# A change to a kernel

A Trainium2 kernel in raw Bass. Each change is traced through the code before it is run; then its result is given, and at the end why.

## The inputs

From the reference program:

~~~python
D_MODEL = 1024
BATCH = 1
SEQ = 256
DEPTH = 2
HEAD_DIM = 64
HEADS_PER_GROUP = 8
DILATION_GROUPS = ((128, 1), (512, 4), (2048, 16))
N_GROUPS = len(DILATION_GROUPS)
ATTN_WIDTH = N_GROUPS * HEADS_PER_GROUP * HEAD_DIM
ATTN_OUT_WIDTH = HEADS_PER_GROUP * HEAD_DIM
CONV_CH = D_MODEL
CONV_WIDTH = 31
D_FF = ((8 * D_MODEL // 3 + 255) // 256) * 256
IN_WIDTH = 3 * ATTN_WIDTH + 2 * CONV_CH + 2 * D_MODEL
ROPE_THETA = 10000.0
Q_BLOCK = 128
EPS = 1e-6
NEG = -1e30
MIX_WIDTH = D_MODEL
FOURIER_WIDTH = MIX_WIDTH // 2
N_HEADS = (MIX_WIDTH - FOURIER_WIDTH) // HEAD_DIM
N_KV_HEADS = 2
KV_GROUP = N_HEADS // N_KV_HEADS
WINDOW = 128
BLOCK = 128
D_FF_2 = 2816
CONV_WIDTH_2 = 3
Q_COLS = N_HEADS * HEAD_DIM
KV_COLS = N_KV_HEADS * HEAD_DIM
IN_COLS = FOURIER_WIDTH + Q_COLS + 2 * KV_COLS
_drawn_inputs = setup_inputs
def setup_inputs(seed=0):
    out = dict(first_inputs(seed))
    for name, value in second_inputs(seed + 1).items():
        if name != "x":
            out[name + "_2"] = value
    return out
def setup_inputs(seed=0):
    import zlib
    import numpy as np
    out = dict(_drawn_inputs(seed))
    spreads = {}
    factors = {'ffn1_norm': 3.976,
     'mix_norm': 4.738,
     'q_norm': 8.0,
     'k_norm': 8.0,
     'conv_ln_g': 3.813,
     'conv_ln_b': 3.227,
     'ffn2_norm': 4.735,
     'norm1_2': 3.7,
     'b_fourier_2': 3.787,
     'q_norm_2': 8.0,
     'k_norm_2': 8.0,
     'sink_2': 8.0,
     'g_fourier_out_2': 6.17,
     'g_attn_out_2': 5.374,
     'norm2_2': 5.554,
     'conv_b_2': 5.508}
    for name, (base, spread) in spreads.items():
        noise = np.random.default_rng([zlib.crc32(name.encode()), seed]).standard_normal(out[name].shape)
        drawn = base * np.exp(spread * noise) if base else spread * noise
        out[name] = __import__('jax').numpy.asarray(drawn.astype(out[name].dtype))
    for name, factor in factors.items():
        out[name] = (out[name] * factor).astype(out[name].dtype)
    return out
~~~

## The kernel

This version passes the check below. Parts that the changes do not touch are left out, as marked.

~~~python
import math
import numpy as np
import concourse.bass as bass
from concourse import mybir
F32 = mybir.dt.float32
F32R = mybir.dt.float32r
ALU = mybir.AluOpType
ACT = mybir.ActivationFunctionType
AX = mybir.AxisListType
P = 128
D = 1024
S = 256
KT = D // P
# ... lines 14 to 17 left out
HD = 64
HEADS = 8
GROUPS = 3
TAPS = 31
HALF = TAPS // 2
EPS = 1e-6
NEG = -1e30
TAPS_GLU, TAPS_QK, TAPS_V, TAPS_HEAD = 7, 6, 8, 16
SLOTS = 3
CW = 16 * P
UPW = 2 * HALF + S
OUT_BANKS = (6, 0, 1, 2)
OUT_BANKS2 = (0, 1, 2, 7)
QK_CHUNKS = 6
ROWS = 2 * QK_CHUNKS
# ... lines 33 to 35 left out
QK0 = GLU0 + 8
V0 = QK0 + 12
GATE0 = V0 + 2
# ... lines 39 to 52 left out
P1 = {}
P2 = {}
def _columns(table, spec):
    at = 0
# ... lines 57 to 60 left out
NP1 = _columns(P1, [("ffn1", 8), ("mix", 8), ("ffn2", 8), ("final", 8), ("glu_b", 16), ("qk_b", 24),
                    ("gate_b", 16), ("qk_g", 6), ("conv_w", 8 * TAPS), ("conv_b", 8), ("ln_g", 8),
# ... lines 63 to 65 left out
C = {}
NCONST = _columns(C, [("ident", P), ("ones", P), ("heads", P), ("rot", P), ("cos1", S), ("sin1", S),
                      ("cos2", S), ("sin2", S), ("eps", 1),
                      ("sums", 2 * HD - 2), ("mask1", 4 * S), ("mask2", 2 * S)])
# ... lines 70 to 73 left out
LN_BANK = 1
QK_ORDER = ((0, 0), (1, 0), (0, 2), (1, 2), (0, 4), (1, 4), (0, 1), (1, 1), (0, 3), (1, 3), (0, 5), (1, 5))
def qk_tile(i):
    of_k, c = QK_ORDER[i]
    return 2 * (QK_CHUNKS * of_k + c)
def qk_gain(i):
    of_k, c = QK_ORDER[i]
    return GROUPS * of_k + c // 2
# ... lines 82 to 88 stand in the diff
    return c in (B_K, B_V, B_SEQ, B_WO0 + 3, B_WO0 + 4)
class Count:
    def __init__(self, start):
        self.n = dict(start)
        self.loops = []
        self.followed = set()
    def at(self, name, ahead=0):
        v = self.n.get(name, 0) + ahead
        for reg, per in self.loops:
            if per.get(name, 0):
                v = reg * per[name] + v
        return v
    def up(self, name, k=1):
        self.n[name] = self.n.get(name, 0) + k
        self.followed.add(name)
# ... lines 104 to 106 left out
        before = dict(self.n), self.followed
# ... lines 108 to 110 left out
        before = dict(self.n), self.followed
# ... lines 112 to 116 left out
    def leave(self, before, times):
        _, per = self.loops.pop()
        before, outer = before
        wrong = {k: (self.n[k] - before.get(k, 0), per.get(k, 0)) for k in self.followed
                 if self.n[k] - before.get(k, 0) not in (0, per.get(k, 0))}
        assert not wrong, wrong
        self.followed = outer
        for k, v in per.items():
            self.n[k] = before.get(k, 0) + v * times
_FFN_LOOP = dict(hi=3, lo=3, pe=3, slot=3, load0=16, load1=16, load2=16, half=1, up=2, silu=2, prod=2,
                 hidhi=2, hid=2)
PER_FFN1 = dict(_FFN_LOOP)
PER_FFN2 = dict(_FFN_LOOP, tap0=2, conv3=2, link=2)
def _stream(chunks):
    return dict(hi=chunks, lo=chunks, pe=chunks, slot=chunks, load0=16 * chunks // 3,
                load1=16 * chunks // 3, load2=16 * chunks // 3)
def _ffns(n):
    return dict(half=n * (PAIRS - 1), up=n * JT, silu=n * JT, prod=n * JT, hidhi=n * JT, hid=n * JT,
# ... lines 135 to 141 stand in the diff
PER_LAYER2 = dict(
    _stream(CHUNKS2), **_ffns(1), x=8, sq=8, ssum=2, stat=2, std=2, h32=8, hhi=8, h=8, prm=1,
    z=3, zsq=3, qstat=2, qvar=2, qstd=2, qrstd=2, rot=3, rope=3, qbc=3, qk=3, v=1, s=4, nm=16, p=16, pn=8, pt=8, ptc=8,
    o=4, yc=4, asq=4, asum=1, astat=1, astd=1, uhi=2, uh=2, dft=1, ghi=4, g=4, seq=1, fhi=2, f=2, yf=2, fsum=1, fstat=1,
    fstd=1, mf=4, mixhi=4, mixh=4, wo=1, tap0=JT, conv3=JT, link=1 + 2 * 2 + 3 + 1 + 8 + 2 + 1 + 2 + 1 + 1 + JT)
# ... lines 147 to 153 stand in the diff
             "yf", "fsum", "fstat", "fstd", "mf", "wo")
def build(nc, d):
    sem = {n: nc.alloc_semaphore("s_" + n) for n in Semaphores.NAMES}
    load = [nc.alloc_semaphore(f"s_load{i}") for i in range(SLOTS)]
    state = {"at": -(-nc.sbuf_base // 64) * 64}
    def sb(name, shape, dt, at=None):
        size = int(np.prod(shape[1:])) * 4
        if at is None:
            at = state["at"]
            state["at"] += -(-size // 64) * 64
        return nc.alloc_sbuf_tensor_at(name, shape, dt, offset=at)
# ... lines 165 to 171 left out
    const = sb("const", [P, C["mask1"]], F32)
    eps = const[:, C["eps"]:C["eps"] + 1]
# ... lines 174 to 178 left out
    qk_bg = sb("qk_bg", [P, 4 * QK_CHUNKS], F32)
    gate_hb = sb("gate_hb", [P, 16], F32)
    std = sb("std", [P, 2, S], F32)
    rstd = sb("rstd", [P, 2, S], F32)
    small = sb("small", [P, 96], F32)
    at_a = state["at"]
    qk = sb("qk", [P, 24, S], F32)
# ... lines 186 to 195 left out
    at_u = state["at"]
    upad = sb("upad", [P, KT, UPW], F32)
    n_hi = sb("n_hi", [P, KT, S], F32R, at_u)
    n_lo = sb("n_lo", [P, KT, S], F32R, at_u + KT * S * 4)
    yt_hi = sb("yt_hi", [P, 4, S], F32R, at_u)
    yt_lo = sb("yt_lo", [P, 4, S], F32R, at_u + 4096)
    cv = sb("cv", [P, KT, S], F32)
    gate = sb("gate", [P, 16, S], F32)
    bv = sb("bv", [P, GROUPS * 512], F32, at_u + (KT * UPW + KT * S) * 4)
    spread = sb("spread", [P, 2 * ROWS * HD], F32, at_u + (KT * UPW + KT * S) * 4 + 10240)
    at_t = state["at"]
    z = sb("z", [P, 2, S], F32)
    zsq = sb("zsq", [P, 2, S], F32)
    state["at"] += 4096
# ... lines 210 to 218 stand in the diff
    pt_sb = sb("pt_sb", [P, 2, 4, P], F32, at_t + 4096)
    sgm = sb("sgm", [P, 2, S], F32, at_t)
    f_hi = sb("f_hi", [P, 4, S], F32R, at_a)
    f_lo = sb("f_lo", [P, 4, S], F32R, at_a + 4096)
    qk2 = sb("qk2", [P, 5, S], F32, at_a + 8192)
    v2 = sb("v2", [P, 2, P], F32, at_a + 13312)
    epsv = sb("epsv", [P, S], F32, at_a + 14336)
    pt2 = sb("pt2", [P, 2, 4, P], F32, at_a + 16384)
# ... lines 227 to 230 left out
    p2 = sb("p2", [P, 2, 2, 2, S + 4], F32, at_t + 2048)
    zsq2 = sb("zsq2", [P, 2, S], F32, at_t)
    ub = sb("ub", [P, 2, 2, S + 2], F32, at_a)
    c3 = sb("c3", [P, 2, 2, S], F32, at_a + 6144)
    g_hi = sb("g_hi", [P, 2, 2, 512], F32R, at_u)
    g_lo = sb("g_lo", [P, 2, 2, 512], F32R, at_u + 8192)
    yf = sb("yf", [P, 4, S], F32, at_u + 16384)
    ysq = sb("ysq", [P, 4, S], F32, at_u + 20480)
    spread2 = sb("spread2", [P, 2, 3 * P], F32, at_u + 24576)
    assert at_u + 28672 <= at_t
    psum = nc.alloc_psum_tensor("bank", [P, 8, 512], F32)
    bank = [psum[:, i, :] for i in range(8)]
    ident = const[:, C["ident"]:C["ident"] + P]
    ones = const[:, C["ones"]:C["ones"] + P]
    heads = const[:, C["heads"]:C["heads"] + P]
    rot = const[:, C["rot"]:C["rot"] + P]
    nmx, den, rden, _, nsink = (small[:, 16 * i:16 * i + 16] for i in range(5))
    def col(table, name, i=0):
        return prm[:, table[name] + i:table[name] + i + 1]
# ... lines 250 to 252 left out
        return t.rearrange("p (i e) -> p e i", e=2)
    def evens_first(t):
        return t.rearrange("p (e i) -> p e i", e=2)
    def sp_program(sp):
        cnt = Count({})
        def chunk(c, src, half):
            sp.wait_ge(sem["lo"], cnt.up("lo"))
            w = CW // 2 if half else CW
# ... lines 261 to 272 stand in the diff
                for k in range(3):
                    chunk(cb + k, stream[i * 3 + (layer * chunks + cb + k)], False)
                cnt.leave(before, PAIRS)
        def first_stream(stream):
            sp.wait_ge(sem["lo"], cnt.up("lo"))
            sp.dma_start(raw[:, 0, 0:CW // 2], stream[0][:, 0:CW // 2]).then_inc(sem["load0a"], 16)
            sp.dma_start(raw[:, 0, CW // 2:CW], stream[0][:, CW // 2:CW]).then_inc(load[0], 16)
            for k in range(1, 3):
                chunk(k, stream[k], False)
            with sp.Fori(0, PAIRS - 1) as i:
# ... lines 283 to 286 left out
        for l in range(L):
# ... lines 288 to 292 left out
            sp.dma_start(bv[:, :], d["bv"][l]).then_inc(sem["bv"], 16)
            if l == 0:
                sp.dma_start(mask_f[:, :, :].rearrange("p a b -> p (a b)"), d["const"][:, C["mask1"]:C["mask2"]])\
                    .then_inc(sem["mask1"], 16)
            sp.dma_start(spread[:, :], d["spread"]).then_inc(sem["bv"], 16)
            for c in range(VA0, FFN2_0):
                chunk(c, d["w1"][l * CHUNKS1 + c], half_chunk_1(c))
                i = c - QK0 - 5
                if 0 <= i < 2 * QK_CHUNKS:
                    turn_halves(i)
            ffn_stream(l, d["w1"], FFN2_0, CHUNKS1)
            cnt.end(layer, dict(lo=CHUNKS1, zg=2 * QK_CHUNKS, rope=2 * QK_CHUNKS))
        for l in range(L):
            layer = cnt.begin()
            chunk(0, d["w2"][l * CHUNKS2], half_chunk_2(0))
            if l == 0:
                sp.dma_start(mask2[:, :, :].rearrange("p a b -> p (a b)"), d["const"][:, C["mask2"]:NCONST])\
                    .then_inc(sem["mask2"], 16)
                halves = d["spread"].rearrange("p (j c) -> p j c", j=2)
                sp.dma_start(spread2[:, :, :], halves[:, :, 0:3 * P]).then_inc(sem["spread2"], 16)
# ... lines 313 to 318 left out
    def pe_program(pe):
        cnt = Count(dict(lo=SLOTS))
# ... lines 321 to 326 left out
        def take(name, k=1):
            pe.wait_ge(sem[name], cnt.up(name, k))
        def tile(part, c, i, n=P):
            return part[:, c % SLOTS, i * P:i * P + n]
        def gates_and_values(t):
            c, out = GATE0 + t, bank[GATE_BANKS[t % 2]]
            take("lo")
            late = late_spread_at(t)
# ... lines 335 to 341 stand in the diff
                               h_hi[:, k, :], h_lo[:, k, :], start=(k == 0 and j == 0))
            last.then_inc(sem["pe"], 1)
        def pairs(c, out, k0, nk, a_hi, a_lo, start, ready=None, stat_after=None, by_halves=False):
            if by_halves:
                pe.wait_ge(sem["lo0a"], 1)
            else:
                take("lo")
            for k in range(nk):
# ... lines 350 to 366 left out
        def spare_products(n):
            for _ in range(n):
                mm(bank[6][:, 0:S], ones, const[:, C["cos1"]:C["cos1"] + S], start=True, stop=True)
        def summed_stat():
            take("ssum")
            pe.wait_ge(sem["const"], 16)
# ... lines 373 to 376 left out
        def down(c, first=False):
            take("lo")
            for k in range(2):
# ... lines 380 to 382 left out
                last.then_inc(sem["half" if k == 0 else "pe"], 1)
# ... lines 384 to 422 left out
        def qk_tail1(i):
            if 1 <= i <= 2 * QK_CHUNKS:
                take("z")
                m = (i - 1) % QK_CHUNKS
                if i - 1 == QK_CHUNKS:
                    pe.wait_ge(sem["qstd"], cnt.at("qstd", 1))
                w = C["sums"] + HD - 2 - 2 * m
                for j in range(2):
                    last = mm(bank[7][j * HD:(j + 1) * HD, 0:S], const[:, w:w + HD], zgsq[:, j, :], start=(m == 0),
                              stop=(m == QK_CHUNKS - 1), skip_group_check=True)
                last.then_inc(sem["qstat"], 1)
            for c in spread_at(i):
                if c == 0:
                    take("qrstd")
                if c >= 2:
                    pe.wait_ge(sem["qk"], first["qk"] + c - 1)
                for j in range(2):
                    half = slice(j * HD, (j + 1) * HD)
                    at = j * ROWS * HD + c * P
                    last = mm(bank[3 + 2 * (c % 2) + j][:, 0:S], spread[half, at:at + P], rstd[half, 0, :],
                              start=True, stop=True)
                last.then_inc(sem["qbc"], 1)
        def late_spread(c):
            if c == QK_CHUNKS:
                take("qrstd")
            pe.wait_ge(sem["qk"], first["qk"] + c)
            for j in range(2):
                at = j * ROWS * HD + (c - QK_CHUNKS) * P
                last = mm(bank[LN_BANK][:, j * S:(j + 1) * S], spread[:, at:at + P], rstd[:, 1, :], start=True, stop=True)
            last.then_inc(sem["qbc"], 1)
        def score_pair(u):
# ... lines 454 to 457 left out
            for g in range(GROUPS):
                n = S if g == 0 else P
                cols = slice(0, S) if g == 0 else slice(qt * P, (qt + 1) * P)
                for e in range(2):
                    r = slice(e * HD, (e + 1) * HD)
                    last = mm(bank[3 + e][:, at:at + n], qk[r, 4 * g + hp, qt * P:(qt + 1) * P],
                              qk[r, 12 + 4 * g + hp, cols], start=(g == 0), stop=True, skip_group_check=True)
# ... lines 465 to 476 left out
        def value_pair(u):
# ... lines 478 to 481 left out
            for b, (g, kt) in enumerate(((0, 0), (0, 1), (1, qt), (2, qt))):
                for e in range(2):
                    v = g * 512 + (2 * hp + e) * HD
                    last = mm(bank[Y_BANK][e * HD:(e + 1) * HD, qt * P:(qt + 1) * P], v_sb[:, kt, v:v + HD],
# ... lines 486 to 505 left out
        def layer1(l):
            first["qk"] = cnt.at("qk")
# ... lines 508 to 522 left out
            pe.wait_ge(sem["bv"], cnt.up("bv", 32))
# ... lines 524 to 533 left out
            pe.wait_ge(sem["qk"], first["qk"] + QK_CHUNKS)
            score_pair(0)
            for t in range(8):
                if t == 0:
                    take("v")
                if t >= 2:
                    pe.wait_ge(sem["gate"], cnt.at("gate", t - 1))
                gates_and_values(t)
                transpose_pair(t)
                if t == 3:
                    pe.wait_ge(sem["qk"], first["qk"] + 2 * QK_CHUNKS)
# ... lines 545 to 611 left out
        def head_stats(i):
            take("zsq")
            if i == 2:
                pe.wait_ge(sem["qvar"], cnt.at("qvar", 1))
# ... lines 616 to 619 left out
            if i:
                last.then_inc(sem["qstat"], 1)
        def turned(i):
            take("z")
            if i:
                pe.wait_ge(sem["rope"], first["rope"] + i)
            width = S if i == 0 else 2 * S
            at = 0 if i == 0 else 2 * i - 1
            mm(bank[6][:, 0:width], rot, zz[:, at:at + width // S, :], start=True, stop=True).then_inc(sem["rot"], 1)
        def head_norms(i):
# ... lines 630 to 634 left out
            last.then_inc(sem["qbc"], 1)
        def scores2(h):
            if h in (0, 2):
                pe.wait_ge(sem["qk"], first["qk"] + 2 + h // 2)
# ... lines 639 to 655 left out
        def values2(h):
            pe.wait_ge(sem["ptc"], cnt.at("ptc", 2 * h + 2))
            if h == 0:
                take("v")
                pe.wait_ge(sem["rope"], first["rope"] + 3)
# ... lines 661 to 827 left out
    def act_program(act):
        cnt = Count(dict(pe=SLOTS))
        now = {"x": x, "wide": sq}
        fn = nc.scalar.activation
        def take(name, k=1):
            act.wait_ge(sem[name], cnt.up(name, k))
        def split(c, half=False):
            s = c % SLOTS
            w = CW // 2 if half else CW
            act.wait_ge(load[s], cnt.up(f"load{s}", 16))
            act.wait_ge(sem["pe"], cnt.up("slot"))
            fn(hi[:, s, 0:w], raw[:, s, 0:w], ACT.Copy).then_inc(sem["hi"], 1)
        def load_sqrt():
            act.wait_ge(sem["const"], 16)
            fn(small[:, 90:91], eps, ACT.Sqrt)
        def final_norm():
# ... lines 844 to 847 left out
            act.wait_ge(sem["const"], 16)
            take("stat")
            fn(std[:, 0, :], bank[7][:, 0:S], ACT.Sqrt, scale=1.0 / D, bias=eps).then_inc(sem["std"], 1)
# ... lines 851 to 859 left out
        def projection(c0, half):
            for m in range(KT):
                split(c0 + m + 2, half(c0 + m + 2))
# ... lines 863 to 866 left out
        def scaled_std():
            load_sqrt()
            take("stat")
            fn(std[:, 0, :], bank[7][:, 0:S], ACT.Sqrt, scale=1.0 / D, bias=eps).then_inc(sem["std"], 1)
# ... lines 871 to 881 left out
        def ffn1(cb):
# ... lines 883 to 891 left out
            with act.Fori(0, PAIRS - 2) as i:
# ... lines 893 to 897 left out
                take("half")
# ... lines 899 to 913 left out
            split(c + 5)
            cnt.up("half")
            cnt.up("pe", 4)
        def qk_step1(i):
            take("pe")
            if i < 2 * QK_CHUNKS:
                src = bank[(QK0 + i) % 3]
                if i >= 3:
# ... lines 922 to 928 stand in the diff
                take("qstat")
            if i in (QK_CHUNKS, 2 * QK_CHUNKS):
                fn(std[:, 0, :], bank[7][:, 0:S], ACT.Sqrt, scale=1.0 / HD, bias=eps).then_inc(sem["qstd"], 1)
            if i < 2 * QK_CHUNKS:
                for j in range(2):
                    last = fn(zgsq[:, j, :], src[:, j * S:(j + 1) * S], ACT.Square, bias=col(P1, "qk_b", qk_tile(i) + j))
                last.then_inc(sem["z"], 1)
        def exps_pair(u):
            for e in range(2):
                take("nm")
                i = 2 * u + e
                fn(p_sb[:, e, :], p_sb[:, e, :], ACT.Exp, scale=-1.0, bias=nmx[:, i:i + 1],
                   accum_out=den[:, i:i + 1]).then_inc(sem["p"], 1)
        def normed_pair(u):
            take("rd")
            for e in range(2):
                i = 2 * u + e
                fn(p_sb[:, e, :], p_sb[:, e, :], ACT.Copy, scale=rden[:, i:i + 1]).then_inc(sem["pn"], 1)
# ... lines 947 to 953 left out
        def first_high(half):
            cols = slice(half * CW // 2, (half + 1) * CW // 2)
            if half == 0:
# ... lines 957 to 959 left out
            fn(hi[:, 0, cols], raw[:, 0, cols], ACT.Copy).then_inc(sem["hi0a" if half == 0 else "hi"], 1)
# ... lines 961 to 972 left out
        def layer1(l):
# ... lines 974 to 988 left out
            fn(std[:, 0, :], bank[7][:, 0:S], ACT.Sqrt, scale=1.0 / D, bias=eps)
            fn(small[:, 92:94], bank[6][:, 0:2], ACT.Sqrt, scale=1.0 / D, bias=eps).then_inc(sem["std"], 1)
# ... lines 991 to 997 left out
            for t in range(8):
# ... lines 999 to 1001 left out
                if t >= 2:
                    act.wait_ge(sem["u"], cnt.at("u", t - 1))
                fn(sgm[:, t % 2, :], bank[c % 3][:, S:2 * S], ACT.Sigmoid, bias=col(P1, "glu_b", 8 + t))\
                    .then_inc(sem["sig"], 1)
            take("u", 8)
            take("bg")
            for i in range(2 * QK_CHUNKS + 2):
# ... lines 1009 to 1015 stand in the diff
                exps_pair(t)
                normed_pair(t)
                split(GATE0 + t + 2, half_chunk_1(GATE0 + t + 2))
                if t:
                    take("o")
                    if t % 2 == 0:
                        y_copy(t // 2 - 1)
                take("pe")
                for j in range(2):
                    last = fn(gate[:, 2 * t + j, :], bank[GATE_BANKS[t % 2]][:, j * S:(j + 1) * S], ACT.Tanh, scale=0.5,
                              bias=gate_hb[:, 2 * t + j:2 * t + j + 1])
                last.then_inc(sem["gate"], 1)
# ... lines 1028 to 1039 left out
            fn(std[:, 0, :], bank[LN_BANK][:, 0:S], ACT.Sqrt, scale=1.0 / D, bias=eps).then_inc(sem["cstd"], 1)
            def norm_silu(p):
                take("cn")
                for j in range(2):
                    t = 2 * p + j
                    last = fn(cv[:, t, :], sq[:, t, :], ACT.Silu, scale=col(P1, "ln_g", t), bias=col(P1, "ln_b", t))
# ... lines 1046 to 1071 left out
        def tap0(u, at):
            take("up")
            for e in range(2):
                last = fn(c3[:, u, e, :], ub[:, u, e, 0:S], ACT.Identity, scale=at(4 * e), bias=at(4 * e + 3))
# ... lines 1076 to 1079 left out
        def ffn2(cb):
            split(cb + 2)
            scaled_std()
            tap0(0, lambda q: col(P2, "conv", q))
# ... lines 1084 to 1086 left out
            tap0(1, lambda q: col(P2, "conv", 8 + q))
            silu2(1)
            cnt.up("pe", 2)
            with act.Fori(0, PAIRS - 2) as i:
                before = cnt.enter(i, PER_FFN2)
                def at(u):
                    return lambda q: prm[:, bass.ds(i * 16 + (P2["conv"] + 16 + 8 * u + q), 1)]
# ... lines 1094 to 1100 left out
                take("half")
# ... lines 1102 to 1107 left out
            tap0(0, lambda q: col(P2, "conv", 16 * (PAIRS - 1) + q))
# ... lines 1109 to 1112 left out
            tap0(1, lambda q: col(P2, "conv", 16 * (PAIRS - 1) + 8 + q))
# ... lines 1114 to 1117 left out
            cnt.up("half")
# ... lines 1119 to 1121 left out
        def head_inputs(i):
            take("pe")
            nt, at = (1, 0) if i == 0 else (2, 2 * i - 1)
            src = two(bank[i])[:, 0:nt, :]
            fn(zsq2[:, 0:nt, :], src, ACT.Square).then_inc(sem["zsq"], 1)
            fn(zz[:, at:at + nt, :], src, ACT.Copy, scale=col(P2, "k_g" if i == 0 else "q_g")).then_inc(sem["z"], 1)
        def head_std(i):
            take("qvar")
            fn(std[:, i, :], std[:, i, :], ACT.Sqrt).then_inc(sem["qstd"], 1)
        def exps2(h):
            for i in range(4):
                take("nm")
                at = 4 * h + i
                src = p2[:, h % 2, i // 2, i % 2, 0:S + 1]
                fn(src, src, ACT.Exp, scale=-1.0, bias=nmx[:, at:at + 1], accum_out=den[:, at:at + 1]).then_inc(sem["p"], 1)
# ... lines 1137 to 1145 left out
        def dft_high(st, part):
            src = bank[st] if part == 0 else bank[(2, 7)[st]]
            fn(g_hi[:, st, part, :], src[:, :], ACT.Copy, scale=small[:, 94 + st:95 + st]).then_inc(sem["ghi"], 1)
        def mix_high(tiles, src):
            for b in range(2):
                take("mf")
                high_part(h_hi[:, tiles + 2 * b:tiles + 2 * b + 2, :], src[:, 2 * b:2 * b + 2, :], "mixhi")
        def layer2():
# ... lines 1154 to 1160 left out
            fn(small[:, 92:94], bank[4][:, 0:2], ACT.Sqrt, scale=1.0 / D, bias=eps).then_inc(sem["std"], 1)
# ... lines 1162 to 1209 left out
            fn(std[:, 0, :], bank[3][:, 0:S], ACT.Sqrt, scale=1.0 / 512, bias=eps).then_inc(sem["astd"], 1)
            mix_high(4, ya)
            take("pe")
            for b in range(2):
                for j in range(2):
                    m = 2 * b + j
                    last = fn(yf[:, m, :], bank[(2, 7)[b]][:, j * S:(j + 1) * S], ACT.Identity, bias=col(P2, "four_b", m))
# ... lines 1217 to 1219 left out
            fn(std[:, 1, :], bank[4][:, 0:S], ACT.Sqrt, scale=1.0 / 512, bias=eps).then_inc(sem["fstd"], 1)
# ... lines 1221 to 1232 left out
        act.dma_start(prm[:, 0:KT], d["prm"][:, P1["ffn1"]:P1["ffn1"] + KT]).then_inc(sem["gains"], 16)
# ... lines 1234 to 1236 left out
        act.dma_start(const[:, :], d["const"][:, 0:C["mask1"]]).then_inc(sem["const"], 16)
# ... lines 1238 to 1249 left out
    def dve_program(v):
        cnt = Count(dict(pe=SLOTS))
# ... lines 1252 to 1254 left out
        def take(name, k=1):
            v.wait_ge(sem[name], cnt.up(name, k))
        def pe_after(c):
            return start["pe"] + (c + 1)
        def link(ins):
            ins.then_inc(sem["link"], 1)
            v.wait_ge(sem["link"], cnt.up("link"))
        def split(c, half=False):
            s = c % SLOTS
            w = CW // 2 if half else CW
            take("hi")
            v.tensor_tensor(lo[:, s, 0:w], raw[:, s, 0:w], hi[:, s, 0:w].bitcast(F32), ALU.subtract)\
                .then_inc(sem["lo"], 1)
# ... lines 1268 to 1272 left out
        def final_norm(last_layer):
            cnt.up("sq", 4)
            take("std")
            link(v.reciprocal(rstd[:, 0, :], std[:, 0, :]))
            for p in range(4):
                for t in (2 * p, 2 * p + 1):
                    out, src, scale = x[:, t, :], x[:, t, :], rstd[:, 0, :]
                    if last_layer:
                        out, src, scale = natural(sq[:, t, :]), evens_first(src), evens_first(scale)
                    last = v.scalar_tensor_tensor(out, src, col(P1, "final", t), scale, ALU.mult, ALU.mult)
                last.then_inc(sem["x"], 1)
        def gain_of(table, gain, t):
# ... lines 1285 to 1287 left out
            return col(table, gain, t)
        def scale_x(p, table, gain):
            take("x")
            for j in range(2):
                t = 2 * p + j
                last = v.tensor_scalar(now["wide"][:, t, :], now["x"][:, t, :], gain_of(table, gain, t), None, ALU.mult)
# ... lines 1294 to 1297 left out
        def summed_squares():
            take("sq", 4)
            link(v.tensor_tensor(xsq[:, 0:4, :], xsq[:, 0:4, :], xsq[:, 4:8, :], ALU.add))
            link(v.tensor_tensor(xsq[:, 0:2, :], xsq[:, 0:2, :], xsq[:, 2:4, :], ALU.add))
            v.tensor_tensor(xsq[:, 0, :], xsq[:, 0, :], xsq[:, 1, :], ALU.add).then_inc(sem["ssum"], 1)
        def scaled_rstd():
            take("std")
            link(v.reciprocal(rstd[:, 0, :], std[:, 0, :]))
        def up(u, c, out):
            v.wait_ge(sem["pe"], c)
            v.tensor_tensor(out, two(bank[u][:, :]), rstd[:, 0, :].unsqueeze(1).broadcast_to([P, 2, S]), ALU.mult)\
                .then_inc(sem["up"], 1)
        def product(u, value_of):
            take("silu")
            v.tensor_tensor(prod_t[:, u, :], silu_t[:, u, :], value_of[:, u, 1, :], ALU.mult).then_inc(sem["prod"], 1)
# ... lines 1313 to 1318 left out
        def add_to_x(b, p, factor):
            part = now["x"][:, 2 * p:2 * p + 2, :]
            v.scalar_tensor_tensor(part, two(bank[b][:, :]), factor, part, ALU.mult, ALU.add).then_inc(sem["x"], 1)
# ... lines 1322 to 1345 left out
        def projection(c0, half, factor, table, gain):
            for m in range(KT):
                split(c0 + m + 2, half(c0 + m + 2))
# ... lines 1349 to 1355 left out
        def ffn1(cb, gain=None):
# ... lines 1357 to 1383 left out
            split(c + 3)
            last_hidden(0)
            up(1, pe_after(c + 1), up_t[:, 1, :, :])
            product(1, up_t)
            last_hidden(1)
            split(c + 4)
            if gain:
                scaled_residual(c + 3, 0.5, P1, gain)
# ... lines 1392 to 1403 stand in the diff
            v.wait_ge(sem["rope"], roped["rope"] + c + 1)
            t = qk[:, qk_tile(c):qk_tile(c) + 2, :]
            norm_of = two(bank[LN_BANK]) if late else psum[:, 3 + 2 * (c % 2):5 + 2 * (c % 2), 0:S]
            v.tensor_tensor(t, norm_of, t, ALU.mult).then_inc(sem["qk"], 1)
        def scaled_min(u):
            for e in range(2):
                take("s")
                i = 2 * u + e
                v.tensor_tensor_reduce(p_sb[:, e, :], bank[3 + e][:, :], mask_f[:, u % 2, :], -(HD ** -0.5), 3e38,
                                       ALU.add, ALU.min, nmx[:, i:i + 1]).then_inc(sem["nm"], 1)
        def inverse_sums(u):
            take("p", 2)
            v.reciprocal(rden[:, 2 * u:2 * u + 2], den[:, 2 * u:2 * u + 2]).then_inc(sem["rd"], 1)
        def conv_taps(u_done):
            for q in range(4):
                v.wait_ge(sem["u"], u_done + (2 * q + 2))
                before = [None, None]
                for k in range(TAPS):
                    for j in range(2):
                        t = 2 * q + j
                        src = upad[:, t, k:k + S]
                        w = col(P1, "conv_w", t * TAPS + k)
                        if k == 0:
                            ins = v.tensor_scalar(cv[:, t, :], src, w, col(P1, "conv_b", t), ALU.mult, ALU.add)
                        else:
                            v.wait_ge(sem["link"], before[j])
                            ins = v.scalar_tensor_tensor(cv[:, t, :], src, w, cv[:, t, :], ALU.mult, ALU.add)
                        if k < TAPS - 1:
                            ins.then_inc(sem["link"], 1)
                            before[j] = cnt.up("link")
# ... lines 1434 to 1436 left out
        def add_values(g, c, scale=None):
            v.wait_ge(sem["pe"], pe_after(c))
            for st in range(2):
                out, psum_v = v_sb[:, st, g * 512:(g + 1) * 512], bank[V_BANKS[g][st]][:, :]
                if scale is None:
                    last = v.tensor_tensor(out, psum_v, bv[:, g * 512:(g + 1) * 512], ALU.add)
                else:
                    last = v.scalar_tensor_tensor(out, psum_v, scale[:, st:st + 1], bv[:, g * 512:(g + 1) * 512],
                                                  ALU.mult, ALU.add)
            last.then_inc(sem["v"], 1)
        def first_low(half):
            cols = slice(half * CW // 2, (half + 1) * CW // 2)
            if half == 0:
# ... lines 1450 to 1452 left out
            v.tensor_tensor(lo[:, 0, cols], raw[:, 0, cols], hi[:, 0, cols].bitcast(F32), ALU.subtract)\
                .then_inc(sem["lo0a" if half == 0 else "lo"], 1)
        def first_inputs():
            def arrived(p):
                v.wait_ge(sem[f"xld{p}"], 16)
                v.sem_inc(sem["x"], 1)
                scale_x(p, P1, "ffn1")
# ... lines 1460 to 1475 left out
        def layer1(l):
# ... lines 1477 to 1479 left out
            else:
# ... lines 1481 to 1483 left out
                prepare(P1, "ffn1")
            roped["rope"] = cnt.at("rope")
# ... lines 1486 to 1489 left out
            take("std")
            link(v.reciprocal(small[:, 94:96], small[:, 92:94]))
            link(v.reciprocal(rstd[:, 0, :], std[:, 0, :]))
            split(VA0 + 4)
            take("bv", 32)
            add_values(0, VA0 + 1, small[:, 94:96])
            for p in range(4):
                n32 = sq[:, 2 * p:2 * p + 2, :]
                v.tensor_tensor(n32, n32, rstd[:, 0, :].unsqueeze(1).broadcast_to([P, 2, S]), ALU.mult)\
# ... lines 1499 to 1503 left out
            add_values(1, VA0 + 3, small[:, 94:96])
            v.memset(upad[:, :, 0:HALF], 0.0)
            v.memset(upad[:, :, HALF + S:UPW], 0.0)
# ... lines 1507 to 1509 left out
            def some_taps(n):
                for _ in range(n):
                    next(conv, None)
            for t in range(8):
                c = GLU0 + t
                split(c + 2)
                take("sig")
                v.scalar_tensor_tensor(natural(upad[:, t, HALF:HALF + S]), evens_first(bank[c % 3][:, 0:S]),
                                       col(P1, "glu_b", t), evens_first(sgm[:, t % 2, :]), ALU.add, ALU.mult)\
                    .then_inc(sem["u"], 1)
                if t == 1:
                    for g in range(2 * GROUPS):
                        b = P1["qk_b"] + 4 * g
                        v.tensor_scalar(qk_bg[:, 4 * g:4 * g + 4], prm[:, b:b + 4], col(P1, "qk_g", g), None, ALU.mult)
                    v.tensor_scalar(gate_hb[:, :], prm[:, P1["gate_b"]:P1["gate_b"] + 16], 0.5, None, ALU.mult)\
# ... lines 1525 to 1559 stand in the diff
                some_taps(TAPS_HEAD - 3 * len(late_spread_at(t)) if t < 6 else 8 * TAPS)
            split(GATE0 + 9, half_chunk_1(GATE0 + 9))
            take("mu")
            for t in range(KT):
                v.scalar_tensor_tensor(evens_first(sq[:, t, :]), natural(bank[LN_BANK][:, 0:S]), -1.0 / D,
                                       natural(cv[:, t, :]), ALU.mult, ALU.add).then_inc(sem["cc"], 1)
            for b in range(2):
                take("ythi")
                low_part(yt_lo[:, 2 * b:2 * b + 2, :], y_t[:, 2 * b:2 * b + 2, :], yt_hi[:, 2 * b:2 * b + 2, :], "yth")
            split(PROJ0 + 2, True)
            take("gate", 8)
            link(v.tensor_scalar(gate[:, 8:16, :], gate[:, 8:16, :], 1.0, None, ALU.add))
            take("cstd")
            link(v.reciprocal(rstd[:, 0, :], std[:, 0, :]))
            def normed(p):
                for j in range(2):
                    last = v.tensor_tensor(sq[:, 2 * p + j, :], sq[:, 2 * p + j, :], rstd[:, 0, :], ALU.mult)
# ... lines 1577 to 1594 left out
            for p in range(4):
# ... lines 1596 to 1601 left out
                v.scalar_tensor_tensor(t1[:, :, :], gate[:, 2 * p:2 * p + 2, :], 1.0, two(a[:, :]), ALU.add, ALU.mult)
                for j in range(2):
                    last = v.scalar_tensor_tensor(t2[:, j, :], b[:, j * S:(j + 1) * S], col(P1, "proj_b", 2 * p + j),
                                                  gate[:, 8 + 2 * p + j, :], ALU.add, ALU.mult)
                link(last)
                v.tensor_tensor(sq[:, 2 * p:2 * p + 2, :], t1[:, :, :], t2[:, :, :], ALU.add).then_inc(sem["mix"], 1)
            mix_low(3)
            projection(WOUT0, half_chunk_1, 0.5, P1, "ffn2")
# ... lines 1610 to 1612 left out
        def conv3(u, at):
            take("tap0")
            for e in range(2):
                last = v.scalar_tensor_tensor(c3[:, u, e, :], ub[:, u, e, 1:S + 1], at(4 * e + 1), c3[:, u, e, :],
                                              ALU.mult, ALU.add)
            link(last)
            for e in range(2):
                last = v.scalar_tensor_tensor(c3[:, u, e, :], ub[:, u, e, 2:S + 2], at(4 * e + 2), c3[:, u, e, :],
                                              ALU.mult, ALU.add)
            last.then_inc(sem["conv3"], 1)
        def ffn2(cb):
# ... lines 1624 to 1626 left out
            link(v.memset(ub[:, :, :, S + 1:S + 2], 0.0))
# ... lines 1628 to 1630 left out
            conv3(0, lambda q: col(P2, "conv", q))
# ... lines 1632 to 1634 left out
            conv3(1, lambda q: col(P2, "conv", 8 + q))
# ... lines 1636 to 1639 left out
                def at(u):
                    return lambda q: prm[:, bass.ds(i * 16 + (P2["conv"] + 16 + 8 * u + q), 1)]
# ... lines 1642 to 1657 left out
            conv3(0, lambda q: col(P2, "conv", 16 * (PAIRS - 1) + q))
# ... lines 1659 to 1662 left out
            conv3(1, lambda q: col(P2, "conv", 16 * (PAIRS - 1) + 8 + q))
# ... lines 1664 to 1673 left out
        def rope2(i):
            take("rot")
            nt, at = (1, 0) if i == 0 else (2, 2 * i - 1)
            c2, s2 = (const[:, C[n]:C[n] + S].unsqueeze(1).broadcast_to([P, nt, S]) for n in ("cos2", "sin2"))
            v.tensor_tensor(r1[:, 0:nt, :], zz[:, at:at + nt, :], c2, ALU.mult)
            link(v.tensor_tensor(r2[:, 0:nt, :], two(bank[6])[:, 0:nt, :], s2, ALU.mult))
            v.tensor_tensor(head_tiles(i), r1[:, 0:nt, :], r2[:, 0:nt, :], ALU.add).then_inc(sem["rope"], 1)
        def head_tiles(i):
            return qk2[:, 4:5, :] if i == 0 else qk2[:, 2 * i - 2:2 * i, :]
        def head_var(i):
            take("qstat")
            v.scalar_tensor_tensor(std[:, i, :], bank[7][:, 0:S], 1.0 / HD, epsv[:, :], ALU.mult, ALU.add)\
                .then_inc(sem["qvar"], 1)
        def head_rstd(i):
            take("qstd")
            v.reciprocal(rstd[:, i, :], std[:, i, :]).then_inc(sem["qrstd"], 1)
        def head_scale(i):
            take("qbc")
            v.wait_ge(sem["rope"], roped["rope"] + i + 1)
            t = head_tiles(i)
            v.tensor_tensor(t, two(bank[(5, 4, 7)[i]])[:, 0:1 if i == 0 else 2, :], t, ALU.mult).then_inc(sem["qk"], 1)
        def scaled_min2(h):
            take("s")
            for i in range(4):
# ... lines 1698 to 1701 left out
                v.tensor_tensor_reduce(p[:, 0:S], bank[3 + e][:, qt * S:(qt + 1) * S], mask2[:, qt, :], -(HD ** -0.5),
                                       nsink[:, head:head + 1], ALU.add, ALU.min, nmx[:, at:at + 1]).then_inc(sem["nm"], 1)
        def normed2(h, qt):
            take("p", 2)
            at = 4 * h + 2 * qt
            link(v.reciprocal(rden[:, at:at + 2], den[:, at:at + 2]))
            for e in range(2):
                p = p2[:, h % 2, qt, e, 0:S]
                last = v.tensor_scalar(p, p, rden[:, at + e:at + e + 1], None, ALU.mult)
            last.then_inc(sem["pn"], 1)
        def dft_low(st, part):
            take("ghi")
            src = bank[st] if part == 0 else bank[(2, 7)[st]]
            v.scalar_tensor_tensor(g_lo[:, st, part, :], src[:, :], small[:, 94 + st:95 + st],
                                   g_hi[:, st, part, :].bitcast(F32), ALU.mult, ALU.subtract).then_inc(sem["g"], 1)
        def summed_four(t, name):
            link(v.tensor_tensor(t[:, 0:2, :], t[:, 0:2, :], t[:, 2:4, :], ALU.add))
            v.tensor_tensor(t[:, 0, :], t[:, 0, :], t[:, 1, :], ALU.add).then_inc(sem[name], 1)
        def mix_half(i, src, gain, tiles):
            link(v.reciprocal(rstd[:, i, :], std[:, i, :]))
            for b in range(2):
                for t in (2 * b, 2 * b + 1):
                    last = v.scalar_tensor_tensor(src[:, t, :], src[:, t, :], col(P2, gain, t), rstd[:, i, :], ALU.mult, ALU.mult)
                last.then_inc(sem["mf"], 1)
            for b in range(2):
                take("mixhi")
                low_part(h_lo[:, tiles + 2 * b:tiles + 2 * b + 2, :], src[:, 2 * b:2 * b + 2, :],
# ... lines 1729 to 1732 left out
        def layer2(l):
            start["pe"] = cnt.at("pe")
            roped["rope"] = cnt.at("rope")
            v.tensor_copy(prm[:, 0:NP2], prm_all[:, L * NP1 + l * NP2:L * NP1 + (l + 1) * NP2]).then_inc(sem["prm"], 1)
            take("prm")
            link(v.tensor_scalar(nsink[:, 0:HEADS], prm[:, P2["sink"]:P2["sink"] + HEADS], -1.0, None, ALU.mult))
# ... lines 1739 to 1741 left out
            take("std")
# ... lines 1743 to 1828 left out
    with nc.Block() as block:
        @block.sync
        def _(sp):
            sp_program(sp)
            sp.wait_ge(sem["x"], 4 + L * (PER_LAYER1["x"] + PER_LAYER2["x"]))
            sp.dma_start(d["out"], sq[:, :, :]).then_inc(sem["out"], 16)
            sp.wait_ge(sem["out"], 16)
# ... lines 1836 to 1865 left out
def _constants():
# ... lines 1867 to 1871 left out
    rot = np.zeros((P, P), np.float32)
# ... lines 1873 to 1878 left out
    cos, sin = np.cos(ang).T[i % (HD // 2)], np.sin(ang).T[i % (HD // 2)]
# ... lines 1880 to 1889 left out
        at = C["mask1"] + qt * 2 * S
        c[:, at:at + 2 * S] = np.where(np.concatenate(valid, axis=1), 0, NEG)
        q = (qt * P + i)[:, None]
        at = C["mask2"] + qt * S
# ... lines 1894 to 1897 left out
def _spread():
    half = np.zeros((HD, ROWS * HD), np.float32)
# ... lines 1900 to 1905 left out
def _layout(i):
    w1, bv, prm = [], [], []
# ... lines 1908 to 1967 left out
    return dict(x=x, w1=np.stack(w1), w2=np.stack(w2), bv=np.stack(bv), prm=np.concatenate(prm, axis=1),
                const=_constants(), spread=_spread())
# ... lines 1970 to 1980 left out
~~~

## The check

Each version is built for the chip and then run in the instruction-level simulator with its race detector on. The run must end, and the outputs must be finite and agree with the reference within bounds. A version can fail by a data race, a semaphore race, a deadlock, NaN or inf, wrong values, a read of memory that it has not written, or a refusal by the build. The simulator fills memory that was never written with NaN and refuses most reads of bytes that still belong to an earlier tile.

## Change 1, to the kernel above

~~~diff
--- before.py
+++ after.py
@@ -82,7 +82,7 @@
 def spread_at(i):
     return {8: [0], 9: [1], 10: [2], 11: [3], 12: [4], 13: [5]}.get(i, [])
 def late_spread_at(t):
-    return {0: [6, 7], 1: [8, 9], 2: [10], 3: [11]}.get(t, [])
+    return {0: [6], 1: [7, 8], 2: [9, 10], 3: [11]}.get(t, [])
 def half_chunk_1(c):
     return PROJ0 <= c < FFN2_0
 def half_chunk_2(c):
@@ -135,7 +135,7 @@
                 dpair=3 * n)
 PER_LAYER1 = dict(
     _stream(CHUNKS1), **_ffns(2), x=16, sq=16, stat=4, std=4, h32=16, hhi=16, h=16, prm=1,
-    bv=32, sig=8, u=8, z=12, qstat=12, qstd=2, qrstd=2, qbc=12, zg=12, turn0=6 * 64, turn1=6 * 64, rope=12, qk=12, bg=1, v=3, gate=8,
+    bv=32, sig=8, u=8, z=12, qstat=12, qstd=2, qrstd=2, qbc=12, zg=12, turn0=4 * 64, turn1=4 * 64, turn2=4 * 64, rope=12, qk=12, bg=1, v=3, gate=8,
     s=16, nm=16, p=16, rd=8, pn=16, pt=16, ptc=16, o=8, yc=4, ythi=2, yth=2,
     conv=8, mu=1, cc=8, csq=4, cvar=1, cstd=1, cn=4, cs=4, cshi=4, csh=4, mix=4, mixhi=4, mixh=4,
     ssum=3, link=2 * 3 + 1 + 2 * 2 + KT * (TAPS - 1) + 12 + 2 + 4)
@@ -147,7 +147,7 @@
 class Semaphores:
     NAMES = ("const", "prmld", "gains", "xld0", "xld1", "xld2", "xld3", "load0a", "hi0a", "lo0a", "bv", "mask1", "mask2",
              "spread2", "hi", "lo", "pe", "x", "sq", "stat", "std", "h32", "hhi", "h", "prm", "silu", "prod", "hidhi", "hid",
-             "half", "sig", "u", "z", "zg", "turn0", "turn1", "zsq", "qstat", "qvar", "qstd", "qrstd", "qbc", "bg", "rot",
+             "half", "sig", "u", "z", "zg", "turn0", "turn1", "turn2", "zsq", "qstat", "qvar", "qstd", "qrstd", "qbc", "bg", "rot",
              "rope", "qk", "v", "gate", "s", "nm", "p", "pt", "ptc", "o", "ythi", "yth", "conv", "mu", "cc", "csq", "cvar",
              "cstd", "cn", "cs", "cshi", "csh", "mix", "mixhi", "mixh", "link", "out", "up", "tap0", "dpair", "conv3",
              "uhi", "uh", "dft", "ghi", "g", "seq", "fhi", "f", "ssum", "rd", "pn", "yc", "asq", "asum", "astat", "astd",
@@ -210,9 +210,8 @@
     y_t = sb("y_t", [P, 4, S], F32, state["at"])
     t1 = sb("t1", [P, 2, S], F32)
     t2 = sb("t2", [P, 2, S], F32)
-    zg = sb("zg", [P, 3, 2, S], F32, at_t)
-    zgsq = sb("zgsq", [P, 2, S], F32, at_t + 6144)
-    zr = sb("zr", [P, 2, 2, S], F32, at_t + 8192)
+    zt = sb("zt", [P, 3, 2, 2, S], F32, at_t)
+    zgsq = sb("zgsq", [P, 2, S], F32, at_u + (KT * UPW + KT * S) * 4 + 6144)
     last_hi = sb("last_hi", [P, 2, S], F32R, at_t)
     last_lo = sb("last_lo", [P, 2, S], F32R, at_t + 2048)
     p_sb = sb("p_sb", [P, 2, 2 * S], F32, at_t)
@@ -261,12 +260,12 @@
             sp.dma_start(raw[:, c % SLOTS, 0:w], src[:, 0:w]).then_inc(load[c % SLOTS], 16)
         def turn_halves(i):
             sp.wait_ge(sem["zg"], cnt.up("zg"))
-            if i >= 2:
-                sp.wait_ge(sem["rope"], cnt.at("rope", i - 1))
+            if i >= 3:
+                sp.wait_ge(sem["rope"], cnt.at("rope", i - 2))
             for r in range(0, P, HD // 2):
                 f = r ^ (HD // 2)
-                sp.dma_start(zr[r:r + HD // 2, i % 2, :, :], zg[f:f + HD // 2, i % 3, :, :])\
-                    .then_inc(sem[f"turn{i % 2}"], 16)
+                sp.dma_start(zt[r:r + HD // 2, i % 3, 1, :, :], zt[f:f + HD // 2, i % 3, 0, :, :])\
+                    .then_inc(sem[f"turn{i % 3}"], 16)
         def ffn_stream(layer, stream, cb, chunks):
             with sp.Fori(0, PAIRS) as i:
                 before = cnt.enter(i, dict(lo=3))
@@ -335,7 +334,7 @@
             for k in range(KT):
                 if k == 2 and t:
                     value_pair(t - 1)
-                if k in (4, 7) and late:
+                if late and (k == 7 or (k == 4 and t)):
                     late_spread(late.pop(0))
                 for j in range(2):
                     last = mm3(out[:, j * S:(j + 1) * S], tile(hi, c, 2 * k + j), tile(lo, c, 2 * k + j),
@@ -922,7 +921,7 @@
                     take("rope")
                 for j in range(2):
                     t = qk_tile(i) + j
-                    last = fn(zg[:, i % 3, j, :], src[:, j * S:(j + 1) * S], ACT.Identity, scale=col(P1, "qk_g", qk_gain(i)),
+                    last = fn(zt[:, i % 3, 0, j, :], src[:, j * S:(j + 1) * S], ACT.Identity, scale=col(P1, "qk_g", qk_gain(i)),
                               bias=qk_bg[:, t:t + 1])
                 last.then_inc(sem["zg"], 1)
             if 1 <= i <= 2 * QK_CHUNKS:
@@ -1009,7 +1008,6 @@
                 split(QK0 + i + 2)
                 qk_step1(i)
             take("rope", 3)
-            take("v", 3)
             take("qk", QK_CHUNKS)
             cnt.up("qk", QK_CHUNKS)
             for t in range(8):
@@ -1392,12 +1390,12 @@
             else:
                 residual(c + 3, 0.5)
             split(c + 5)
-        def rope1(i, cos, sin):
-            take(f"turn{i % 2}", 64)
-            v.tensor_tensor(zg[:, i % 3, :, :], zg[:, i % 3, :, :], cos, ALU.mult)
-            link(v.tensor_tensor(zr[:, i % 2, :, :], zr[:, i % 2, :, :], sin, ALU.mult))
+        def rope1(i, turns):
+            take(f"turn{i % 3}", 64)
+            both = zt[:, i % 3, :, :, :]
+            link(v.tensor_tensor(both, both, turns, ALU.mult))
             t = qk_tile(i)
-            v.tensor_tensor(qk[:, t:t + 2, :], zg[:, i % 3, :, :], zr[:, i % 2, :, :], ALU.add)\
+            v.tensor_tensor(qk[:, t:t + 2, :], zt[:, i % 3, 0, :, :], zt[:, i % 3, 1, :, :], ALU.add)\
                 .then_inc(sem["rope"], 1)
         def qk_scale(c, late=False):
             take("qbc")
@@ -1525,35 +1523,40 @@
                         .then_inc(sem["bg"], 1)
                 if t >= 2:
                     some_taps(TAPS_GLU)
-            c1, s1 = const[:, C["cos1"]:C["cos1"] + S], const[:, C["sin1"]:C["sin1"] + S]
-            c1, s1 = (t.unsqueeze(1).broadcast_to([P, 2, S]) for t in (c1, s1))
-            def qk_at(i):
-                if 2 <= i < 2 * QK_CHUNKS + 2:
-                    rope1(i - 2, c1, s1)
-                if i in (QK_CHUNKS + 1, 2 * QK_CHUNKS + 1):
-                    take("qstd")
-                    v.reciprocal(rstd[:, i // (2 * QK_CHUNKS), :], std[:, 0, :]).then_inc(sem["qrstd"], 1)
+            turns = const[:, C["cos1"]:C["cos1"] + 2 * S].rearrange("p (h s) -> p h s", h=2)
+            turns = turns.unsqueeze(2).broadcast_to([P, 2, 2, S])
+            def key_rstd(batch):
+                take("qstd")
+                v.reciprocal(rstd[:, batch, :], std[:, 0, :]).then_inc(sem["qrstd"], 1)
+            for i in range(12):
+                split(QK0 + i + 2)
+                if i >= 2:
+                    rope1(i - 2, turns)
+                if i == QK_CHUNKS + 1:
+                    key_rstd(0)
                 for c in spread_at(i - 1):
                     qk_scale(c)
-            for i in range(12):
-                split(QK0 + i + 2)
-                qk_at(i)
                 some_taps(TAPS_QK)
-            for j in range(2):
-                split(V0 + j + 2)
-                qk_at(12 + j)
-                some_taps(TAPS_V)
-            for c in spread_at(13):
+            split(V0 + 2)
+            rope1(10, turns)
+            for c in spread_at(11):
                 qk_scale(c)
-            add_values(2, V0 + 1)
+            some_taps(TAPS_V)
+            split(V0 + 3)
+            for c in spread_at(12) + spread_at(13):
+                qk_scale(c)
+            rope1(11, turns)
             v.wait_ge(sem["mask1"], 16)
             for t in range(8):
                 scaled_min(t)
+                if t == 0:
+                    key_rstd(1)
                 if t:
                     split(GATE0 + t + 1, half_chunk_1(GATE0 + t + 1))
-                else:
-                    some_taps(3)
                 inverse_sums(t)
+                if t == 0:
+                    add_values(2, V0 + 1)
+                    some_taps(TAPS_V)
                 for c in late_spread_at(t):
                     some_taps(3)
                     qk_scale(c, True)
~~~

### Trace

1. The diff in order.
- `late_spread_at`: late chunks 6..11 are regrouped as [6], [7,8], [9,10], [11].
- `PER_LAYER1` and `NAMES`: `turn0`, `turn1` become three semaphores of 4*64 each.
- Buffers: `zg` and `zr` merge into `zt` [P,3,2,2,S] at `at_t`; `zgsq` moves to the gate base + 6144.
- SP `turn_halves`: slot i%3, with a rope wait one trip looser.
- PE `gates_and_values`: at t=0 a late spread is issued only at k=7.
- ACT: `zg` writes become `zt[:, i%3, 0]`; `take("v", 3)` is removed.
- DVE: `rope1` does one multiply; `key_rstd(1)`, `rope1(11)`, `add_values(2)` and some taps move.

2. `zt` bytes. One slot is 2*2*256*4 = 4096, so three slots are 12288, exactly where old `zg`, `zgsq` and `zr` ended (8192+4096). No growth. Slot 0 is 0..4096, slot 1 4096..8192, slot 2 8192..12288 from `at_t`. `sgm` uses 0..2048, and ACT takes all eight `u` before the first `zt` write. `last_lo` at 2048..4096 belongs to the feed-forward stage; the DMA for i=0 follows `zg`, which follows PE's GLU and QK chunks. Closed.

3. Later tenants: `p_sb` covers slot 0, `pt_sb` slot 1, `y_t` slot 2. Could `scaled_min(0)` overwrite `zt` still in use? It sits after `rope1(11)` on DVE, and every turning DMA was waited for by its own rope. ACT's `take("rope", 3)`, added to nine takes at i=3..11, reaches all 12 ropes before its head loop. Closed.

4. Turn protocol. For i=3 SP waits `cnt.at("rope", 1)`, so rope 0 is finished before slot 0 is refilled. For i=6 it waits for 4 ropes (0..3), and for i=11 for 9 (0..8), leaving slot 2 free of i=8. For i=0..2 the slots are fresh. The semaphore i%3 gets 4 DMAs of 16, i.e. 64 per trip. The next use, trip i+3, is issued only after rope i, which itself waited for the full 64. Can increments of two trips mix? No. Each index has four trips a layer, 4*64, matching the table. The Trainium skill on DMA engines requires the full completion count per in-flight slot, and that holds here.

5. ACT writes `zt[:, i%3, 0]` after its (i-2)th rope take, so rope i-3 has released both halves. SP reads half 0 and writes half 1 after `zg`. DVE multiplies both halves in place only after the turn. No open overlap.

6. The multiply's operands: `both` has free dims (2,2,256). `turns` takes `cos1` and `sin1`, adjacent in `C`, as [P,2,256] and broadcasts to (2,2,256) with steps (256,0,1). h=0 gives cos for the original, h=1 sin for the turned half: the same arithmetic as before. Is the pattern too deep? The Trainium skill page on DVE scalar operands calls the layout three 3-D patterns; three element dims beside the partition fit. `link` separates multiply and add, so the same-engine read after write is guarded.

7. New `zgsq` place. `KT*UPW*4` = 8*286*4 = 9152, a multiple of 64, and `cv` is 8192, so `gate` begins at `at_u`+17344. `bv` fills gate bytes 0..6144, `zgsq` 6144..8192, `spread` 10240..16384. No overlap among these three. `gate` indices 6 and 7 are written at t=3; PE's last `zgsq` read yields `qstat` 12, which ACT takes at i=12. ACT's own take of `qstat` precedes each new Square. Layer-2 tenants `ysq` and `spread2` follow all gate use. Left-out lines could hold another alias; none is printed.

8. Removed `take("v", 3)`. `add_values(2)` reads `bv` bytes 4096..6144, which gate t=2 overwrites. Is that write still ordered? PE does `take("v")` at t=0 before `gates_and_values(0)`, whose end raises `pe`, which ACT takes before gate t=0. Hence even the first gate write follows the `v` increment. Groups 0 and 1 were read earlier on DVE. Closed through PE.

9. Does the moved `add_values(2)` deadlock PE? Chain: `score_pair(0)` precedes PE's `take("v")` and needs `qk` at 6, from DVE's `qk_scale(0..5)`. `scaled_min(0)` takes `s`; ACT `exps_pair(0)` gives `p`; `inverse_sums(0)` takes it; then `add_values(2)` gives `v`. ACT does nothing dependent on gate 0 before `exps_pair(0)`. No cycle. The V banks stay unread longer, but `score_pair(0)` preceded the `v` take before too, and its banks are 3 and 4; everything later follows the take.

10. `rope1(11)` now follows `qk_scale(4)` and `qk_scale(5)`. Those need `qbc` from `qk_tail1(12)` and `(13)`, which wait on `z`, `qk` 3 and 4, and `lo`, none on rope 12. `qk_scale(3)` comes after `rope1(10)`. SP's `turn_halves(11)` follows chunk GATE0+2, whose `lo` wait is for the split of V0+1, done at i=11. ACT's rope take comes after its QK loop. It proceeds.

11. `key_rstd(1)` after `scaled_min(0)`: ACT made `qstd` at i=12 and next writes `std` for `cstd`, much later. `rstd[:,1]` is read by `late_spread(6)`, which takes `qrstd`; it also lies behind `v`, issued after `key_rstd(1)`. The bank-7 sqrt read is ordered before PE goes on by the same chain.

12. Late spreads. t=0: chunk 6 at k=7, `qk` 6 ready. t=1: 7 at k=4 waits `qk` 7 (DVE t=0); 8 at k=7 waits `qk` 8, from DVE t=1, which needs `scaled_min(1)` and `exps_pair(1)`. ACT gets there after gate 0, already finished by PE. t=2: 9 and 10 follow the same pattern. t=3: 11 at k=4, then PE waits `qk` 12 before going on. Each bank-1 rewrite follows the prior `qk_scale`. PE raises and DVE takes `qbc` in one order. `score_pair(1)`'s exact line is omitted, but the old pairing at t=1 already imposed the same dependence.

13. Tap counts change only in placement; t=6 and 7 ask for 8*TAPS, which drains the generator. The riskiest new access is the gate write over `bv` without ACT's own `v` wait; PE's `take("v")` at t=0 closes it. Remaining doubt is an unseen alias in the gap or a builder limit. The forecast is a pass.

Verdict before the run: it passes the check (chance of passing: 84 in 100).

### Result

The version passed the check. It also gave the right result on a Trainium2 chip.

## Why change 1 passed

A near version failed with a semaphore race:

~~~text
SemaphoreRace: SP (I-215) increments semaphore 134:s_turn0 from 64 to 80 and is not ordered after DVE (I-13441)'s wait for it >= 64, which can be met by SP (I-201) (incremented it to 16), SP (I-202) (incremented it to 32), SP (I-203) (incremented it to 48), SP (I-204) (incremented it to 64) and also by SP (I-202) (incremented it to 32), SP (I-203) (incremented it to 48), SP (I-204) (incremented it to 64) and this update: on hardware the wait may pass after either.
~~~

From that version to this one (the hunks that bear on the fault; 4 others are left out):

~~~diff
--- before.py
+++ after.py
@@ -136,5 +136,5 @@
 PER_LAYER1 = dict(
     _stream(CHUNKS1), **_ffns(2), x=16, sq=16, stat=4, std=4, h32=16, hhi=16, h=16, prm=1,
-    bv=32, sig=8, u=8, z=12, qstat=12, qstd=2, qrstd=2, qbc=12, zg=12, turn0=6 * 64, turn1=6 * 64, rope=12, qk=12, bg=1, v=3, gate=8,
+    bv=32, sig=8, u=8, z=12, qstat=12, qstd=2, qrstd=2, qbc=12, zg=12, turn0=4 * 64, turn1=4 * 64, turn2=4 * 64, rope=12, qk=12, bg=1, v=3, gate=8,
     s=16, nm=16, p=16, rd=8, pn=16, pt=16, ptc=16, o=8, yc=4, ythi=2, yth=2,
     conv=8, mu=1, cc=8, csq=4, cvar=1, cstd=1, cn=4, cs=4, cshi=4, csh=4, mix=4, mixhi=4, mixh=4,
@@ -148,5 +148,5 @@
     NAMES = ("const", "prmld", "gains", "xld0", "xld1", "xld2", "xld3", "load0a", "hi0a", "lo0a", "bv", "mask1", "mask2",
              "spread2", "hi", "lo", "pe", "x", "sq", "stat", "std", "h32", "hhi", "h", "prm", "silu", "prod", "hidhi", "hid",
-             "half", "sig", "u", "z", "zg", "turn0", "turn1", "zsq", "qstat", "qvar", "qstd", "qrstd", "qbc", "bg", "rot",
+             "half", "sig", "u", "z", "zg", "turn0", "turn1", "turn2", "zsq", "qstat", "qvar", "qstd", "qrstd", "qbc", "bg", "rot",
              "rope", "qk", "v", "gate", "s", "nm", "p", "pt", "ptc", "o", "ythi", "yth", "conv", "mu", "cc", "csq", "cvar",
              "cstd", "cn", "cs", "cshi", "csh", "mix", "mixhi", "mixh", "link", "out", "up", "tap0", "dpair", "conv3",
@@ -266,5 +266,5 @@
                 f = r ^ (HD // 2)
                 sp.dma_start(zt[r:r + HD // 2, i % 3, 1, :, :], zt[f:f + HD // 2, i % 3, 0, :, :])\
-                    .then_inc(sem[f"turn{i % 2}"], 16)
+                    .then_inc(sem[f"turn{i % 3}"], 16)
         def ffn_stream(layer, stream, cb, chunks):
             with sp.Fori(0, PAIRS) as i:
@@ -1393,5 +1392,5 @@
             split(c + 5)
         def rope1(i, turns):
-            take(f"turn{i % 2}", 64)
+            take(f"turn{i % 3}", 64)
             both = zt[:, i % 3, :, :, :]
             link(v.tensor_tensor(both, both, turns, ALU.mult))
~~~

The easiest place to break was the turning DMAs. With three slots, `if i >= 3:` lets trips 0, 1 and 2 be issued with no rope wait, so all three can be in flight together.

The near version still signalled on `turn{i % 2}`, so trips 0 and 2 shared `turn0`. Its message names DVE's wait for 64, SP's I-201 to I-204 (16 to 64, the first four increments of `turn0`, so trip 0) and I-215 (64 to 80, the fifth, so trip 2's first). Three of trip 0's increments plus one of trip 2's also make 64. The wait could then pass with a quarter of trip 0 not landed.

This version has `.then_inc(sem[f"turn{i % 3}"], 16)` and `take(f"turn{i % 3}", 64)`, with `turn2` and `4 * 64` in the tables. The next user of a semaphore is trip i+3, and SP holds it by `sp.wait_ge(sem["rope"], cnt.at("rope", i - 2))`. That needs ropes 0 to i, and rope i itself follows the full 64. Four DMAs of 16 give 64 per trip.

The rule comes from the message. The DMA page of the Trainium skill agrees: one semaphore per in-flight slot, and only the full count means landed.

The trace in hindsight. The forecast was right. Step 4 decided it: one semaphore per slot, next use only after rope i.

Step 13 is false: "Tap counts change only in placement". From the V chunks through t=0 the requests go from 8+8+3+16=35 to 8+8+16=32, since `some_taps(3)` was removed; the drain at t=6 and 7 takes up the rest.

Step 8 leaned on left-out lines: the printed `take("v")` counts one, while `v=3`, so the other two takes are unprinted. Printed lines also order it: gate t=2 follows `exps_pair(2)`, whose `nm` DVE raises after `add_values(2)`. Steps 7, 9 and 12 also rested on left-out aliases, V banks and `score_pair`. The pass settles the simulator's view of the three-dim broadcast and the aliases; the chip run gave right values.

To carry over. When a DMA ring grows from two slots to three and its reuse wait is loosened by one trip, check that the completion semaphores are indexed by the same slot count, and that each reuse waits for the consumer of the previous full count.
